# A change to a kernel

A Trainium2 kernel in Tile. Each change is traced through the code before it is run; then its result is given, and at the end why.

## The inputs

From the reference program:

~~~python
D_MODEL = 1024
BATCH = 1
SEQ = 1024
DEPTH = 1
CHUNK = 64
N_META = 16
Q_BLOCK = 128
N_PAD = Q_BLOCK - N_META
PREFIX = N_PAD + N_META
MIX_WIDTH = D_MODEL
RET_HEADS = 4
RET_DV = (MIX_WIDTH // 2) // RET_HEADS
RET_DK = RET_DV // 2
FOX_HEADS = 8
FOX_DH = (MIX_WIDTH // 2) // FOX_HEADS
D_FF = 2816
CONV_W = 3
ROPE_BASE = 10000.0
EPS = 1e-6
NEG = -1e30
RET_QK = RET_HEADS * RET_DK
RET_V = RET_HEADS * RET_DV
FOX_W = FOX_HEADS * FOX_DH
SPLIT_POINTS = (RET_QK, 2 * RET_QK, 2 * RET_QK + RET_V, 2 * RET_QK + 2 * RET_V,
                2 * RET_QK + 2 * RET_V + FOX_W, 2 * RET_QK + 2 * RET_V + 2 * FOX_W,
                2 * RET_QK + 2 * RET_V + 3 * FOX_W)
IN_WIDTH = 2 * RET_QK + 2 * RET_V + 3 * FOX_W + FOX_HEADS
kernel_name = "hymba_retention_fox_convffn_block"
_drawn_inputs = setup_inputs
def setup_inputs(seed: int = 0) -> dict:
    key = jax.random.key(seed)
    ks = jax.random.split(key, 13)
    f32 = jnp.float32
    return {
        "x": jax.random.normal(ks[0], (BATCH, SEQ, D_MODEL), f32),
        "meta_tokens": jax.random.normal(ks[1], (N_META, D_MODEL), f32),
        "attn_norm_g": 1.0 + 0.02 * jax.random.normal(ks[2], (DEPTH, D_MODEL), f32),
        "w_in": jax.random.normal(ks[3], (DEPTH, D_MODEL, IN_WIDTH), f32) * D_MODEL ** -0.5,
        "fox_forget_b": jax.random.uniform(ks[4], (DEPTH, FOX_HEADS), f32, 1.0, 5.0),
        "ret_norm_g": 1.0 + 0.02 * jax.random.normal(ks[5], (DEPTH, RET_V), f32),
        "w_out": jax.random.normal(ks[6], (DEPTH, MIX_WIDTH, D_MODEL), f32) * MIX_WIDTH ** -0.5,
        "ffn_norm_g": 1.0 + 0.02 * jax.random.normal(ks[7], (DEPTH, D_MODEL), f32),
        "w_up": jax.random.normal(ks[8], (DEPTH, D_MODEL, 2 * D_FF), f32) * D_MODEL ** -0.5,
        "conv_w": jax.random.normal(ks[9], (DEPTH, CONV_W, D_FF), f32) * CONV_W ** -0.5,
        "conv_b": 0.02 * jax.random.normal(ks[10], (DEPTH, D_FF), f32),
        "w_down": jax.random.normal(ks[11], (DEPTH, D_FF, D_MODEL), f32) * D_FF ** -0.5,
        "final_norm_g": 1.0 + 0.02 * jax.random.normal(ks[12], (D_MODEL,), f32),
    }
def setup_inputs(seed=0):
    import zlib
    import numpy as np
    out = dict(_drawn_inputs(seed))
    spreads = {}
    factors = {'attn_norm_g': 2.919,
     'ret_norm_g': 6.514,
     'ffn_norm_g': 4.136,
     'conv_b': 6.086,
     'final_norm_g': 2.891}
    for name, (base, spread) in spreads.items():
        noise = np.random.default_rng([zlib.crc32(name.encode()), seed]).standard_normal(out[name].shape)
        drawn = base * np.exp(spread * noise) if base else spread * noise
        out[name] = __import__('jax').numpy.asarray(drawn.astype(out[name].dtype))
    for name, factor in factors.items():
        out[name] = (out[name] * factor).astype(out[name].dtype)
    return out
~~~

## The kernel

This version passes the check below. Parts that the changes do not touch are left out, as marked.

~~~python
from contextlib import ExitStack, nullcontext
import numpy as np
import concourse.bass as bass
import concourse.tile as tile
from concourse import mybir
from concourse.bass import bass_isa
from concourse._compat import with_exitstack
F32 = mybir.dt.float32
F32R = mybir.dt.float32r
AF = mybir.ActivationFunctionType
ALU = mybir.AluOpType
PSUM = bass.MemoryType.PSUM
DRAM = bass.MemoryType.DRAM
P = 128
NM = 16
NF = 1024
NT = NM + NF
Q0 = 14
NQ = NT - Q0
KT = 8
# ... lines 21 to 31 left out
S_CW, S_CB, S_FB, S_END = 28, 94, 116, 124
# ... lines 33 to 50 left out
RV = 3
# ... lines 52 to 54 left out
NA = 6
NB_ = 0
RB = 2
# ... lines 58 to 72 left out
def tile_hymba_block(ctx, tc, xt, xn, wrv0, wrv1, wft, wout, wup, wdn, small, cst, rope, dtab, out):
    nc = tc.nc
    act, dve, pool, pe, sp = nc.scalar, nc.vector, nc.gpsimd, nc.tensor, nc.sync
    def f(t):
        return t.bitcast(F32)
    def mk(es, name, bufs=1, **kw):
        return es.enter_context(tc.tile_pool(name=name, bufs=bufs, reuse_waits="tile", **kw))
# ... lines 80 to 86 left out
    mix_d = [dr.tile([P, NQ], F32, name=f"mix{k}") for k in range(KT)]
    def bank(pl):
        n = names[id(pl)]
        return pl.tile([P, 512], F32, tag=n, name=n)
# ... lines 91 to 94 left out
    epsc = cp.tile([P, 1], F32, name="epsc")
# ... lines 96 to 100 left out
    def split(hi, lo, src, eng_lo):
        act.copy(hi, src)
        eng_lo.tensor_tensor(lo, src, f(hi), op=ALU.subtract)
    def rstd(d, n, src, scale, pl):
        pc, fc = (104, 10) if n == NT else (114, 9)
        ps = bank(pl)
        for c in range(fc):
            pe.matmul(ps[:pc, c:c + 1], lhsT=src[:, c::fc], rhs=ones, start=True, stop=True)
        r = cp.tile([P, 10], F32, tag="rst", name="rst", bufs=2)
        act.activation(r[:pc, :fc], ps[:pc, :fc], AF.Sqrt, bias=epsc[:pc], scale=scale)
        dve.reciprocal(r[:pc, :fc], r[:pc, :fc])
        sp.dma_start(d.rearrange("o (p c) -> (o p) c", c=fc), r[:pc, :fc])
    sp_ = mk(ctx, "st", 2)
    wa = ExitStack()
    xp = mk(wa, "xp")
    def xbuf(ci, name):
        return xp.tile([P, KT * 272 if ci == 0 else 2 * NQ], F32R, tag="x0" if ci == 0 else "xc", name=name,
                       bufs=2 if ci == 0 else 6)
    xc = [[xbuf(ci, f"x{e}{ci}")[:, :KT * (b - a)].rearrange("p (k n) -> p k n", k=KT) for e in "hl"]
          for ci, (a, b) in enumerate(zip(XG, XG[1:]))]
    def X(e, k, a, n):
        ci = max(i for i in range(4) if XG[i] <= a)
        return xc[ci][e][:, k, a - XG[ci]:a - XG[ci] + n]
# ... lines 124 to 128 left out
    def stage(nm, dt=F32):
        return sp_.tile([P, NT], dt, tag="st", name=nm)
    def load_ft(name, eng_lo, after=None):
        off = FX[name]
        hs, ls = [], []
        for half in range(2):
            raw = wf.tile([P, 512], F32, tag="raw", name="f_raw", bufs=RB)
            with tc.issue_after(after.ins) if after is not None else nullcontext():
                sp.dma_start(raw, wft[:, off + half * 512:off + (half + 1) * 512])
            h = wg.tile([P, 4, P], F32R, tag="fh", name="f_hi")
            l = wg.tile([P, 4, P], F32R, tag="fl", name="f_lo")
            split(h, l, raw.rearrange("p (a b) -> p a b", b=P), eng_lo)
            hs.append(h)
            ls.append(l)
        return hs, ls
    def proj_t(unit, chunks, t0):
        hs, ls = unit
        pss = []
        for a, n in chunks:
            pss.append(bank(pj)[:, :n])
# ... lines 149 to 153 left out
            yield pss[-1], (a, n)
# ... lines 155 to 160 left out
    def load_rv(p, wr, pool_, k):
        w = RVW[p]
        raw = pool_.tile([P, 520], F32, tag="raw", name="rv_raw", bufs=RV)
        sp.dma_start(raw[:, :w], (wrv0, wrv1)[p][:, k * w:(k + 1) * w])
        h = wr.tile([P, 520], F32R, tag="rh", name="rv_hi", bufs=8)
        l = wr.tile([P, 520], F32R, tag="rl", name="rv_lo", bufs=8)
        split(h[:, :w], l[:, :w], raw[:, :w], (dve if RVE == "dve" or (RVE == "mix" and k % 2) else pool) if p == 0 else (dve, pool)[W1[k]])
        return h, l
    def forget_gates(bb, z):
        n = 9 * NH_F
        zf = z.rearrange("p a b -> p (a b)")
        t1, t2, t3, t4 = [bb.tile([P, n], F32, tag=f"fg{i}", name=f"fg{i}") for i in range(4)]
        dve.scalar_tensor_tensor(t1, zf, -1.0, zf, op0=ALU.mult, op1=ALU.max)
        act.activation(t1, t1, AF.Exp, scale=-1.0)
        dve.tensor_scalar(t2, t1, 1.0, None, op0=ALU.add)
        dve.tensor_scalar(t3, t2, -1.0, None, op0=ALU.add)
        dve.tensor_scalar(t4, t3, 0.0, None, op0=ALU.is_equal)
        act.activation(t2, t2, AF.Ln)
        dve.tensor_tensor(t2, t2, t4, op=ALU.add)
        dve.tensor_tensor(t3, t3, t4, op=ALU.add)
        dve.reciprocal(t3, t3)
        dve.tensor_tensor(t1, t1, t3, op=ALU.mult)
        dve.tensor_tensor(t1, t1, t2, op=ALU.mult)
        dve.tensor_scalar(t2, zf, 0.0, None, op0=ALU.min)
        dve.tensor_tensor(t2, t2, t1, op=ALU.subtract)
        tri = bb.tile([P, 2 * P], F32, tag="tri", name="tri")
        sp.dma_start(tri, cst[:, P:3 * P])
        ps = bank(pq)
        pe.matmul(ps[:, :n], lhsT=tri[:, :P], rhs=t2, start=True, stop=True)
        pe.matmul(ps[:, n:2 * n], lhsT=tri[:, P:], rhs=t2, start=True, stop=True)
# ... lines 191 to 194 left out
        for j in range(1, 8):
            c = slice(NH_F * j, NH_F * (j + 1))
            dve.tensor_tensor(cp_[:, c], cp_[:, c], cp_[:, NH_F * (j - 1):NH_F * j], op=ALU.add)
        dve.tensor_tensor(cs[:, NH_F:], cs[:, NH_F:], cp_[:, :n - NH_F], op=ALU.subtract)
        pst = bank(pq)
# ... lines 200 to 209 left out
    def head_sum(h, rs_, sq, c_):
        pool.partition_all_reduce(rs_, sq, P, bass_isa.ReduceOp.add)
        sp.dma_start(ro_d[h][:, c_], rs_[0:1, :])
    def head_rstd(h):
# ... lines 214 to 216 left out
        act.activation(r[:114, :9], r[:114, :9], AF.Sqrt, bias=epsc[:114], scale=1.0 / P)
        dve.reciprocal(r[:114, :9], r[:114, :9])
        sp.dma_start(ro2, r[:114, :9])
    def retention(p, wt, ps_first):
        rw = RVW[p] - 256
        ots = [gp.tile([P, NQ], F32, tag="g", name="ot") for _ in range(2)]
        dts = []
        for s in range(2):
            dt = bk.tile([P, 514], F32, tag="dt", name="dt", bufs=2)
            sp.dma_start(dt, dtab[2 * p + s])
            dts.append(dt)
        rss = [bb.tile([P, P], F32, tag="rs", name="rs", bufs=2) for _ in range(2)]
# ... lines 229 to 233 left out
        for b in range(4):
# ... lines 235 to 241 left out
            for j in js:
# ... lines 243 to 247 left out
                else:
                    ps = bank(pj)
# ... lines 250 to 253 left out
                if p == 0:
                    dve.scalar_tensor_tensor(z[:r, j, :], ps[:r, 256:264], rj[:r, j:j + 1], sm[:r, S_FB:S_FB + 8],
                                             op0=ALU.mult, op1=ALU.add)
                cw = tb[:r, 0:128].rearrange("p (a c) -> p a c", c=32)
                sw = tb[:r, 128:384].rearrange("p (a b c) -> p a b c", b=2, c=32)
                t1 = bk.tile([P, 4, 2, 32], F32, tag="rt1", name="rt1", bufs=2)
                t2 = bk.tile([P, 4, 2, 32], F32, tag="rt2", name="rt2", bufs=2)
                dve.tensor_tensor(t1[:r], y[:r], cw.unsqueeze(2).to_broadcast([r, 4, 2, 32]), op=ALU.mult)
                dve.tensor_tensor(t2[:r, :, 0, :], y[:r, :, 1, :], sw[:, :, 0, :], op=ALU.mult)
                dve.tensor_tensor(t2[:r, :, 1, :], y[:r, :, 0, :], sw[:, :, 1, :], op=ALU.mult)
                dve.tensor_tensor(t1[:r], t1[:r], t2[:r], op=ALU.add)
                y4 = t1.rearrange("p a b c -> p a (b c)")
# ... lines 266 to 275 left out
            for nm in ("ka", "qa", "ql", "kb", "qb"):
# ... lines 277 to 282 left out
                ps = bank(pq)
# ... lines 284 to 294 left out
            for j in js:
# ... lines 296 to 298 left out
                else:
                    ps = bank(pj)
# ... lines 301 to 309 left out
            for s in range(2):
# ... lines 311 to 315 left out
                for (j, q_) in keys:
                    t0, r = TT[j]
                    n = g1 - q_
                    ps = bank(pq)
# ... lines 320 to 327 left out
                    split(sh[:r, :n], sl[:r, :n], sf[:r, :n], pool)
                    shs.append(sh)
                    sls.append(sl)
                po = bank(pv)
# ... lines 332 to 346 left out
                if b < 3:
                    pu = bank(pv)
# ... lines 349 to 356 left out
                    if b == 0:
                        dve.tensor_tensor(R[hs_], pu[hs_, 0:P], tmp[hs_], op=ALU.add)
                    else:
                        g256 = float((1.0 - 2.0 ** (-5 - h)) ** 256)
                        dve.scalar_tensor_tensor(R[hs_], R[hs_], g256, pu[hs_, 0:P], op0=ALU.mult, op1=ALU.add)
                        dve.tensor_tensor(R[hs_], R[hs_], tmp[hs_], op=ALU.add)
                    dve.tensor_tensor(R[hs_], R[hs_], pu[hs_, P:256], op=ALU.add)
# ... lines 364 to 369 left out
        def fin():
            for s in range(2):
                h = 2 * p + s
                sq = bb.tile([P, NQ], F32, tag="rsq", name="rsq") if p == 0 else stage("rsq")[:, :NQ]
                act.activation(sq, ots[s], AF.Square)
                if p == 1:
                    sqs.append(sq)
                    sp.dma_start(mix_d[h], ots[s])
                else:
                    for hf in range(2):
                        c_ = slice(hf * NQ // 2, (hf + 1) * NQ // 2)
                        rs_ = bb.tile([P, NQ // 2], F32, tag="rss", name="rss")
                        head_sum(h, rs_, sq[:, c_], c_)
# ... lines 383 to 392 left out
    sp.dma_start(sm, small)
    pool.memset(ones, 1.0)
    pool.memset(epsc, EPS)
    warm = cp.tile([P, 1], F32, name="warm")
    act.activation(warm, ones, AF.Sqrt)
# ... lines 398 to 404 left out
    for _ in range(WARM):
        pe.matmul(bank(pv), lhsT=zt[:, 0:P], rhs=zt[:, P:], start=True, stop=True)
# ... lines 407 to 412 left out
    ps_first = ([bank(pj) for _ in range(3)], [bank(pq) for _ in range(3)])
    def load_x(k, gi):
# ... lines 415 to 417 left out
        lx.append(sp.dma_start(xs, xt[:, k * NT + c0:k * NT + c1]))
        if gi == 0:
            wt0.append(load_rv(0, wr, xsp, k))
        g = sm[:, S_AG + k:S_AG + k + 1]
        act.activation(xc[gi][0][:, k, :], xs, AF.Copy, scale=g)
        dve.scalar_tensor_tensor(xc[gi][1][:, k, :], xs, g, f(xc[gi][0])[:, k, :], op0=ALU.mult, op1=ALU.subtract)
    def rt_cols(gi):
        tiles = TT[XT[gi]:XT[gi + 1]]
        n = len(tiles)
        r_ = rts[gi][:, XT[gi]:XT[gi] + n]
        for i, (t0, r) in enumerate(tiles):
            xr = xsp.tile([P, 1024], F32, tag="xr", name="xr", bufs=2)
            lx.append(sp.dma_start(xr[:r], xn[t0:t0 + r, :]))
            act.activation(xr[:r], xr[:r], AF.Square, accum_out=r_[:r, i:i + 1])
        act.activation(r_, r_, AF.Sqrt, bias=epsc, scale=1.0 / 1024)
# ... lines 433 to 447 left out
    mk_ = stage("mk")
# ... lines 449 to 452 left out
    ro_d = [dr.tile([1, NQ], F32, name=f"ro{h}") for h in range(4)]
    def norms():
# ... lines 455 to 457 left out
        ps = bank(pv)
# ... lines 459 to 466 left out
    mixg_d = [dr.tile([P, NQ], F32, name=f"mixg{h}") for h in range(7)]
    def gate(h, gt, o, late=False):
# ... lines 469 to 471 left out
        if late:
            sp.dma_start(o, ro_d[h].to_broadcast([P, NQ]))
# ... lines 474 to 477 left out
    def scale_rows(k):
        raw, rc = stage("sraw")[:, :NQ], stage("src")[:, :NQ]
        sp.dma_start(raw, mix_d[k])
        sp.dma_start(rc, ro_d[k].to_broadcast([P, NQ]))
        pool.tensor_tensor(raw, raw, rc, op=ALU.mult)
        sp.dma_start(mixg_d[k], raw)
    EARLY = 6
    units_w = ["fq0", "fk0", "fv0", "fq1", "fk1", "fv1", "rg2", "fq2", "fk2", "fv2", "rg3", "fq3", "fk3", "fv3"] + [f"wo{d}" for d in range(KT)]
    raws, wts, qst, kst = {}, {}, {}, {}
    def w_dma(u):
        if u < len(units_w):
            nm = units_w[u]
            src = wout[int(nm[2])] if nm[:2] == "wo" else wft[:, FX[nm]:FX[nm] + KT * P]
            raws[u] = []
            for hf in range(2):
                n = (NA - 4) * P if nm[:2] == "wo" and int(nm[2]) < EARLY and hf else 512
                raw = wf.tile([P, 512], F32, tag="raw", name="f_raw", bufs=RB)
                sp.dma_start(raw[:, :n], src[:, hf * 512:hf * 512 + n])
                raws[u].append((raw, n // P))
    gate(0, stage("gate")[:, :NQ], ots[0])
    fin()
    wt1 = [load_rv(1, wr, bb, k) for k in range(KT)]
    gate(1, stage("gate")[:, :NQ], ots[1])
# ... lines 501 to 537 left out
    rs_d = [dr.tile([1, NQ], F32, name=f"rs{i}") for i in range(2)]
    md = [dr.tile([2, 9 * P], F32, name=f"md{i}") for i in range(2)]
    def w_split(u):
        if u < len(units_w):
            wts[u] = []
            for raw, n in raws.pop(u):
                h = wg.tile([P, 4, P], F32R, tag="fh", name="f_hi")
                l = wg.tile([P, 4, P], F32R, tag="fl", name="f_lo")
                split(h[:, :n], l[:, :n], raw.rearrange("p (a b) -> p a b", b=P)[:, :n], dve)
                wts[u].append((h, l))
    def v_tiles(vst, p, g0, g1):
        T = bank(pT)
# ... lines 550 to 552 left out
        for a, b, r in ((g0, min(g1, 8), P), (8, g1, NT - 8 * P)):
            if a < b:
                src = T[:r, (a - g0) * P:(b - g0) * P].rearrange("p (j s e) -> p j s e", s=2, e=64)
                hi, lo = vaH[p % 2][:r, a:b, 0::2, :], vaL[p % 2][:r, a:b, 0::2, :]
                act.copy(hi, src)
                dve.tensor_tensor(lo, src, f(hi), op=ALU.subtract)
    def gate_tail(h, gt):
        o = stage("aux")[:, :NQ]
        act.activation(gt, gt, AF.Silu)
        sp.dma_start(o, ro_d[h].to_broadcast([P, NQ]))
# ... lines 563 to 571 left out
    def dense():
        late, c = [], 0
        def add(*x):
# ... lines 575 to 578 left out
        def tick():
            nonlocal c
            c += 1
            if late and c >= late[0][0]:
                late.pop(0)[1]()
                c = 0
        for u, nm in enumerate(units_w):
            kind, i_ = nm[:2], int(nm[2])
            if kind == "wo":
# ... lines 588 to 594 left out
            else:
                st = stage("vst" if kind == "fv" else "gate")
                st = st[:, :NQ] if kind == "rg" else st
            for ci, (a, n) in enumerate(chunks):
                ps = bank(pj)
                for k in range(KT):
                    w_h, w_l = (t[:, k % 4, :] for t in wts[u][k // 4])
                    for i, (w_, e) in enumerate(((w_h, 0), (w_h, 1), (w_l, 0))):
                        pe.matmul(ps[:, :n], lhsT=w_, rhs=X(e, k, t0 + a, n),
                                  start=(k == 0 and i == 0), stop=(k == KT - 1 and i == 2))
                        yield 120
# ... lines 606 to 613 left out
                if kind == "fv":
                    add((16, lambda st=st, i_=i_, g=VT[ci]: v_tiles(st, i_, *g)))
                if nm == "fv3":
                    for k in (2 * ci, 2 * ci + 1):
                        mt[k] = xbuf(ci, f"m{k}")[:, :2 * NQ].rearrange("p (i n) -> p i n", i=2)
                        if k < NA:
                            load_m(k, mt[k])
                    if ci in (1, 2):
                        add(*[(8, lambda k=k: split_m(k)) for k in (2 * ci - 2, 2 * ci - 1)])
            if kind == "rg":
                add(*[(14, g) for g in gate_tail(i_, st)])
        for _, g in late:
            yield 400
            g()
        wb_done[0] = True
        yield from fill(units_w.index("wo0"))
# ... lines 630 to 651 left out
    def max_step(h, j):
# ... lines 653 to 656 left out
        for ci, a in enumerate(range(0, w, 512)):
            n = min(512, w - a)
            last = a + n == w
            ps = bank(pS)
# ... lines 661 to 672 left out
    def max_rows(h, m2):
        s = h % 2
        T = bank(pT)
# ... lines 676 to 682 left out
    def head_units(h):
        us = []
        for ci, (qs, qn) in enumerate(CHUNKS):
            cur, w = [], 0
            for i, (t0, r) in enumerate(KTILES):
# ... lines 688 to 691 left out
                if w + n > 512:
                    us.append((h, ci, cur))
                    cur, w = [], 0
                cur.append((i, q0, n, w))
                w += n
            us.append((h, ci, cur))
        return us
    units = [u for h in range(NH_F) for u in head_units(h)]
    NU = len(units) // NH_F
    pt, po_ = {}, {}
    def part_s(t):
        h, ci, parts = units[t]
        s = h % 2
        ps = bank(pS)
# ... lines 706 to 708 left out
        for (i, q0, n, off) in parts:
# ... lines 710 to 719 left out
            else:
                spans.append([r, off, off + n])
# ... lines 722 to 731 left out
    def part_v(t):
# ... lines 733 to 735 left out
        P2 = pt.pop(t)[0]
        last_u = t + 1 == len(units) or units[t + 1][:2] != (h, ci)
        if (h, ci) not in po_:
            po_[h, ci] = bank(pO)
# ... lines 740 to 751 left out
        if h not in o_t:
            o_t[h] = fp.tile([P, NQ], F32, tag="o", name="o", bufs=2)
# ... lines 754 to 768 left out
    def norm1(h):
# ... lines 770 to 773 left out
        rc = stage("rc")[:, :NQ] if wA[0] is None else wA[0].tile([P, NQ], F32, tag="rc", name="rc", bufs=1)
        sp.dma_start(rc[HS[s]], rs_d[s].to_broadcast([64, NQ]))
        o_t[h] = (o, rc)
    def norm2(h):
        p, s = divmod(h, 2)
        h_ = HS[s]
        o, rc = o_t.pop(h)
# ... lines 781 to 786 left out
    def load_m(k, m):
        raw = f(m)[:, 1, :]
        with tc.issue_after(dup[0].ins):
            sp.dma_start(raw, mixg_d[k])
    def split_m(k):
        m = mt[k]
        split(m[:, 0, :], m[:, 1, :], f(m)[:, 1, :], dve)
    hres = [dr.tile([P, NQ], F32, name=f"hres{d}") for d in range(EARLY)]
    hst = {}
    def h_load(d):
        if d < EARLY:
            hst[d] = stage("hst")[:, :NQ] if wA[0] is None else wA[0].tile([P, NQ], F32, tag="hst", name="hst", bufs=3)
            sp.dma_start(hst[d], xt[:, d * NT + Q0:(d + 1) * NT])
    def fill(u0):
        pss = {}
        def part(d, ci, ks, first, stop):
            if first:
                pss[ci] = bank(pj)
            ps, (a, n) = pss[ci], CH_Q[ci]
            for k in ks:
                w_h, w_l = (t[:, k % 4, :] for t in wts[u0 + d][k // 4])
                for i, (w_, hl) in enumerate(((w_h, 0), (w_h, 1), (w_l, 0))):
                    pe.matmul(ps[:, :n], lhsT=w_, rhs=mt[k][:, hl, a:a + n],
                              start=(first and k == ks[0] and i == 0), stop=(stop and k == ks[-1] and i == 2))
                    yield 160
            if stop:
                dve.tensor_tensor(hst[d][:, a:a + n], ps[:, :n], hst[d][:, a:a + n], op=ALU.add)
        h_load(0)
        w_dma(u0 + 1)
        for d in range(EARLY):
            h_load(d + 1)
            if d == 0:
                yield from part(d, 0, range(4), True, False)
                yield from part(d, 1, range(4), True, False)
                split_m(4)
                split_m(5)
                yield from part(d, 0, range(4, 6), False, True)
                yield from part(d, 1, range(4, 6), False, True)
            else:
                yield from part(d, 0, range(6), True, True)
                w_split(u0 + d + 1)
                w_dma(u0 + d + 2)
                yield from part(d, 1, range(6), True, True)
# ... lines 830 to 832 left out
            yield from part(d, 2, range(6), True, True)
            sp.dma_start(hres[d], hst[d])
        w_split(u0 + EARLY + 1)
# ... lines 836 to 841 left out
    def run(upto):
        while done[0] < upto:
            c = next(dn, 0)
# ... lines 845 to 849 left out
    F = EARLY * 9 * NA * 160
# ... lines 851 to 858 left out
    with tc.manual_schedule(engines=ENG):
        for s_ in range(2):
            rs_ = fp.tile([P, NQ], F32, tag="o", name="rss", bufs=2)
            head_sum(2 + s_, rs_, sqs[s_], slice(0, NQ))
# ... lines 863 to 879 left out
        for t in range(len(units) + LAG):
            h, at = divmod(t, NU)
            if h < 7:
                want = GOAL[h] + (GOAL[h + 1] - GOAL[h]) * (at + 1) // NU
# ... lines 884 to 886 left out
            if h == 6 and at == 4:
                fqs.close()
                wA[0] = mk(fqs, "wA", side="right")
            if h == 6 and at == 4:
                m7 += [mt[7][:, 0, :], mt[7][:, 1, :]]
            if h == 6 and at == 12:
                load_m(6, mt[6])
            if h == 7 and at == 4:
# ... lines 895 to 899 left out
            if 0 < h and at == 6:
                norm1(h - 1)
            if 0 < h and at == 10:
                norm2(h - 1)
            if t < len(units):
                if h < 7:
                    if at == 0 and h > 0:
                        prep_q(h + 1)
                    if at == 1 and h > 0:
                        prep_k(h + 1)
                    for j in range(9):
                        if SPLIT[j] == at:
                            max_step(h + 1, j)
                    if at == SPLIT[8]:
                        m2 = max_end(h + 1)
                    if at == SPLIT[8] + 1:
                        max_rows(h + 1, m2)
            run(want)
            if t - LAG >= 0:
                part_v(t - LAG)
        run(1 << 50)
    fqs.close()
    fa.close()
    ef.close()
    pa, pb, pc, px = (mk(ctx, n, 2, space=PSUM) for n in ("psa", "psb", "psc", "psx"))
    names.update({id(pa): "psa", id(pb): "psb", id(pc): "psc", id(px): "psx"})
    PAIR = ((0, 514, 258, 2), (514, 512, 256, 0))
    ORD = (6, 7, 0, 1, 2, 3, 4, 5)
    SEQ = (("A11", "B11"), ("S2", "T2"), ("A12", "B21"), ("S3", "T3"), ("S1", "T1"), ("A22", "T4"), ("S4", "B22"))
    CK = (KT - NA) * P
    KH = NFT // 2
    bo, ho, hz = (ExitStack() for _ in range(3))
    b0 = mk(bo, "b0", side="right")
    h1 = mk(ho, "h1", side="right")
    wo = mk(ho, "wo", side="right")
    h0 = mk(hz, "h0", side="right")
    Hp = [(h0, h1)[p].tile([P, KT, PAIR[p][1]], F32, name=f"Hp{p}") for p in range(2)]
    hsave = [dr.tile([P, NQ], F32, name=f"hs{d}") for d in range(KT)]
    ops = [{}, {}]
    def b_tile(p, nm):
        if p == 0:
            ops[p][nm] = b0.tile([P, 2, 4, 258 if nm in ("B11", "B21") else 256], F32R, name=f"B0{nm}")
        else:
            n = 256
            t = xp.tile([P, KT * 272], F32R, tag="x0", name=f"B1{nm}", bufs=2) if nm == "B11" else \
# ... lines 945 to 959 stand in the diff
        pss = [bank((pa, pb)[di % 2]) for _ in ch]
        k0 = NA if d < EARLY else 0
        for k in range(k0, KT):
            if d < EARLY:
                w_h, w_l = (w_[:, (k - NA) * P:(k - NA + 1) * P] for w_ in w)
            else:
                w_h, w_l = (w_[:, k % 4, :] for w_ in w[k // 4])
            for i, (w_, hl) in enumerate(((w_h, 0), (w_h, 1), (w_l, 0))):
                for ps, (a, n) in zip(pss, ch):
                    pe.matmul(ps[:, :n], lhsT=w_, rhs=mt[k][:, hl, c0 + a:c0 + a + n],
                              start=(k == k0 and i == 0), stop=(k == KT - 1 and i == 2))
            if k == KT // 2:
                yield None
        yield pss, ch
    accs = [None, None]
    def rest_h(p, d, r):
        c0, cw, _, _ = PAIR[p]
        for ps, (a, n) in zip(*r):
            hsl = Hp[p][:, d, a:a + n]
            dve.tensor_tensor(hsl, ps[:, :n], hsl, op=ALU.add)
        sp.dma_start(hsave[d][:, c0:c0 + cw], Hp[p][:, d, :])
        if d == ORD[0]:
# ... lines 982 to 990 stand in the diff
        ps = bank(px)
        m = len(starts)
        for j, s_ in enumerate(starts):
            pe.matmul(ps[:, j:j + 1], lhsT=accs[p][:, s_:s_ + P], rhs=ones, start=True, stop=True)
        r = wo.tile([P, 5], F32, tag="fr", name="fr", bufs=2)[:, :m]
        act.activation(r, ps[:, :m], AF.Sqrt, bias=epsc, scale=1.0 / 1024)
        dve.reciprocal(r, r)
        dgs = []
        for j in range(m):
            dgs.append(wo.tile([P, P], F32, tag="dg", name="dg", bufs=3))
            dve.tensor_scalar(dgs[-1], idf, r[:, j:j + 1], None, op0=ALU.mult)
            if j == 2:
                yield
        pr = bank(px)
        for j in range(m):
            o_ = pr[:, j * P:(j + 1) * P] if j < 4 else ps[:, P:2 * P]
            pe.matmul(o_, lhsT=on, rhs=dgs[j], start=True, stop=True)
        yield [(pr, 0, 512)] + ([(ps[:, 2 * P - 2:2 * P], 512, 2)] if p == 0 else [])
    def build(p, prs):
# ... lines 1010 to 1015 stand in the diff
                dve.tensor_tensor(h2, h2, sm[:, S_FG:S_FG + KT].unsqueeze(2).broadcast_to([P, KT, 2]), op=ALU.mult)
                dve.tensor_tensor(h2, h2, prs[1][0].unsqueeze(1).broadcast_to([P, KT, 2]), op=ALU.mult)
            h = H_[:, d, :512]
            dve.scalar_tensor_tensor(h, h, sm[:, S_FG + d:S_FG + d + 1], prs[0][0], op0=ALU.mult, op1=ALU.mult)
        def hi(t, src):
            act.copy(t[:, 0], src)
        def lo(t, src, eng):
            eng.tensor_tensor(t[:, 1], src, f(t[:, 0]), op=ALU.subtract)
        half = lambda i, c, w=256: H_[:, 4 * i:4 * i + 4, c:c + w]
        B11, B12, B21, B22 = (half(i, c) for i in range(2) for c in (off, c2))
        def raw(nm, i, c, w):
            t = b_tile(p, nm)
            src = half(i, c, w)
# ... lines 1029 to 1041 stand in the diff
        for d in range(2, 4):
            hn(d)
# ... lines 1044 to 1065 stand in the diff
    raws = {}
    def raw_load(ft, pl):
        raws[ft] = [pl.tile([P, 2, 512], F32, tag="uraw", name="u_raw", bufs=2) for _ in range(2)]
        for hf in range(2):
            sp.dma_start(raws[ft][hf].rearrange("p a b -> p (a b)"), wup[ft, :, hf * 1024:(hf + 1) * 1024])
    srcs, units_u, first = {}, {}, {}
    def sums(ft, nm):
        r0, r1 = raws[ft]
        A = {"A11": r0[:, 0], "A21": r0[:, 1], "A12": r1[:, 0], "A22": r1[:, 1]}
        s_ = srcs.setdefault(ft, dict(A))
        t = Wr.tile([P, 512], F32, tag=nm, name=nm)
        x, y, o = {"S1": ("A21", "A22", ALU.add), "S2": ("S1", "A11", ALU.subtract),
                   "S3": ("A11", "A21", ALU.subtract), "S4": ("A12", "S2", ALU.subtract)}[nm]
        pool.tensor_tensor(t, s_[x], s_[y], op=o)
        s_[nm] = t
    def split_u(t, src, eng):
        act.copy(t[:, 0], src)
        eng.tensor_tensor(t[:, 1], src, f(t[:, 0]), op=ALU.subtract)
    def unit(ft, i):
        nm = SEQ[i][0]
        if (ft, i) in first:
            t = first[ft, i]
        else:
            t = Wu.tile([P, 2, 512], F32R, tag="unit", name="unit", bufs=5)
        split_u(t, srcs[ft][nm], dve)
        units_u[ft, i] = t
    BK = {}
    def prod(ft, i, p):
        nm = SEQ[i][1]
        n = 258 if p == 0 and i in (0, 2) else 256
        key = (ft, p, "ababcbc"[i])
        new = i in (0, 1, 4)
        if new:
            BK[key] = bank({"a": pa, "b": pb, "c": pc}[key[2]])
        ps = BK[key]
        w, o = units_u[ft, i], ops[p][nm]
        for k in range(4):
            for j, (wi, hl) in enumerate(((0, 0), (0, 1), (1, 0))):
                pe.matmul(ps[:, :n], lhsT=w[:, wi, k * P:(k + 1) * P], rhs=o[:, hl, k, :],
                          start=(new and k == 0 and j == 0), stop=(k == 3 and j == 2), skip_group_check=not new)
    s1t, ats, bts = {}, {}, {}
    def post(ft, i, p):
        c0, _, n, off = PAIR[p]
        B_ = lambda x: BK[ft, p, x][:, off if x == "a" else 0:][:, :256]
        fr = 512 * p
        if i == 0:
            s1t[p] = Wu.tile([P, 256], F32, tag=f"s1{p}", name="s1")
            act.copy(s1t[p], B_("a"))
        elif i == 1:
            if p == 0:
                ats[ft] = Wu.tile([P, NQ], F32, tag="at", name="at")
            at = ats[ft]
            dve.tensor_tensor(at[:, c0 + n:c0 + n + 256], B_("b"), s1t[p], op=ALU.add)
        elif i == 2:
# ... lines 1120 to 1126 stand in the diff
            dve.tensor_tensor(x, B_("c"), x, op=ALU.add)
        elif i == 5:
            dve.tensor_tensor(bts[ft][:, fr:fr + 256], B_("b"), s1t[p], op=ALU.add)
        else:
            x = ats[ft][:, c0 + n:c0 + n + 256]
            dve.tensor_tensor(x, B_("c"), x, op=ALU.add)
    cas, us = {}, {}
    def conv1(ft):
        at = ats[ft]
        cw = [sm[:, S_CW + 22 * i + ft:S_CW + 22 * i + ft + 1] for i in range(3)]
        ca = cas[ft] = stage("ca")[:, :NF]
        act.activation(ca, at[:, 0:NF], AF.Copy, scale=cw[0])
        dve.scalar_tensor_tensor(ca, at[:, 1:1 + NF], cw[1], ca, op0=ALU.mult, op1=ALU.add)
        dve.scalar_tensor_tensor(ca, at[:, 2:2 + NF], cw[2], ca, op0=ALU.mult, op1=ALU.add)
    u_d = {nm: dr.tile([KH, P, 512], F32, name=f"u{nm}") for nm in ("B11", "B12", "B21", "B22", "T1", "T2", "T3", "T4")}
    s_d = {nm: dr.tile([KH, P, 512], F32, name=f"w{nm}") for nm in ("S1", "S2", "S3", "S4")}
    old = {}
    def t_load(kt):
        old[kt] = po_s.tile([P, 2, 512], F32, tag="old", name="old")
        sp.dma_start(old[kt][:, 0], u_d["T1"][kt])
        sp.dma_start(old[kt][:, 1], u_d["B12"][kt])
    def conv2(ft):
        ca = cas.pop(ft)
        act.activation(ca, ca, AF.Silu, bias=sm[:, S_CB + ft:S_CB + ft + 1])
        u = us[ft] = po_s.tile([P, 2, 512], F32, tag="u", name="u", bufs=2)
        dve.tensor_tensor(u.rearrange("p a b -> p (a b)"), bts.pop(ft), ca, op=ALU.mult)
        hi = ft // KH
        kt = ft % KH
        for t_ in range(2):
            sp.dma_start(u_d[f"B{1 + hi}{1 + t_}"][kt], u[:, t_])
    def tsum(ft):
        u = us.pop(ft)
        kt = ft % KH
        def one(nm, x, y):
            tg = "T2" if nm == "T1" else nm
# ... lines 1162 to 1165 left out
        if ft < KH:
            one("T1", u[:, 1], u[:, 0])
        else:
            o = old.pop(kt)
            t2 = one("T2", u[:, 1], o[:, 0])
            one("T3", u[:, 1], o[:, 1])
            one("T4", u[:, 0], t2)
    sdt = {}
    def sd_load(ft):
        kt, hf = divmod(ft, 2)
        sdt[0] = sd_buf[:, 0:1024].rearrange("p (a b) -> p a b", a=4)
        sdt[1] = sd_buf[:, 1024:2048].rearrange("p (a b) -> p a b", a=4)
# ... lines 1178 to 1180 left out
    def sd_sum(ft):
# ... lines 1182 to 1184 left out
        pool.tensor_tensor(S1, A21, A22, op=ALU.add)
# ... lines 1186 to 1188 left out
        for nm, t in zip(("S1", "S2", "S3", "S4"), (S1, S2, S3, S4)):
            sp.dma_start(s_d[nm][kt][:, 256 * hf:256 * hf + 256], t)
    DSEQ = (("A11", "B11"), ("S2", "T2"), ("A12", "B21"), ("S3", "T3"), ("S1", "T1"), ("A22", "T4"), ("S4", "B22"))
# ... lines 1192 to 1197 left out
    def d_load(g):
        if g < 7 * KH and g not in d_raw:
            i, kt = divmod(g, KH)
            pl, tg, nb = (Wr, "uraw", 2) if g < 2 else (dp[0], "draw", 6)
            d_raw[g] = pl.tile([P, 2, 512], F32, tag=tg, name="d_raw", bufs=nb)
            for x in range(2):
                sp.dma_start(d_raw[g][:, x], d_src(DSEQ[i][x], kt))
    def d_unit():
        g, x = divmod(d_next[0], 2)
        if g >= 7 * KH:
            return
        d_next[0] += 1
        if x == 0:
            d_load(g)
        i, kt = divmod(g, KH)
        pl, nb = (Wu, 5) if g < 2 else (dp[1], 12)
        t = pl.tile([P, 2, 512], F32R, tag="unit", name="d_u", bufs=nb)
        split_u(t, d_raw[g][:, x], dve)
        d_units[g, x] = t
        if x == 1:
            d_raw.pop(g)
            if dp[0] is not None:
                d_load(g + 5)
    X = Y = None
    def d_mm(g, j, c, n, new):
        i, kt = divmod(g, KH)
        a_, b_ = d_units[g, 0], d_units[g, 1]
        ps = (X, Y)[i in (1, 3, 5)][j]
        for m, (wi, hl) in enumerate(((0, 0), (0, 1), (1, 0))):
            pe.matmul(ps[:, c:c + n], lhsT=a_[:, wi, j * P:(j + 1) * P], rhs=b_[:, hl, c:c + n],
                      start=(new and m == 0), stop=(kt == KH - 1 and m == 2), skip_group_check=i in (2, 3, 5, 6))
    wz = ExitStack()
# ... lines 1230 to 1261 stand in the diff
        rest_h(1, 7, r)
        wb.close()
        Wr = mk(wz, "Wr")
# ... lines 1265 to 1293 stand in the diff
        post(0, 0, 0)
        next(bld)
        next(bld)
        unit(0, 3)
        lastp = [(1, 0)]
        for x, (i, p) in enumerate([(2, 0), (3, 0), (4, 0), (0, 1), (1, 1), (5, 0), (2, 1), (6, 0),
                                    (3, 1), (4, 1), (5, 1), (6, 1)]):
            prod(0, i, p)
            post(0, *lastp.pop())
            next(bld, None)
            if x == 0:
                unit(0, 4)
            if x == 3:
                unit(0, 5)
            if x == 4:
                unit(0, 6)
            if x == 7:
                for _ in bld:
                    pass
                ho.close()
                po_ = mk(bo, "po", side="right")
                raw_load(1, po_)
                sums(1, "S1")
                sums(1, "S2")
            if x >= 9:
                unit(1, x - 9)
            if x == 10:
                sums(1, "S3")
            lastp.append((i, p))
        po_s = po_
        sd_load(0)
        for ft in range(1, NFT):
            pl = (Wr, po_s)
            for i in range(7):
# ... lines 1328 to 1330 left out
                if (pf, pi) == (0, 6):
                    post(0, *lastp.pop())
# ... lines 1333 to 1346 left out
                if i == 5:
                    sd_sum(ft - 1)
                    sd_load(ft)
                g = 7 * ft + i + LA
                if g < 7 * NFT:
                    unit(*divmod(g, 7))
                else:
                    d_unit()
                if ft + 1 < NFT:
                    if i in (3, 4, 6):
                        sums(ft + 1, {3: "S1", 4: "S2", 6: "S3"}[i])
        post(NFT - 1, 6, 0)
        post(NFT - 1, 6, 1)
        conv1(NFT - 1)
        conv2(NFT - 1)
        tsum(NFT - 1)
        sd_sum(NFT - 1)
        bo.close()
        do = ExitStack()
        dp[0] = mk(do, "dr", side="right")
        dp[1] = mk(do, "du", side="right")
        for g in range(2, 6):
            d_load(g)
        H2 = [xp.tile([P, 2 * NQ], F32, tag="xc", name=f"H{i}", bufs=6)[:, :2 * NF].rearrange("p (a n) -> p a n", a=2)
              for i in range(4)]
        H = [H2[d % 4][:, d // 4] for d in range(KT)]
        H0, H1 = slice(0, 512), slice(512, NF)
        X = [bank(pl) for pl in (pa, pa, pc, pc)]
        Y = [bank(pl) for pl in (pb, pb, px, px)]
        s1d = {}
        def d_post(i, j):
# ... lines 1378 to 1384 stand in the diff
                    pool.tensor_tensor(H[d][:, c], H[d][:, c], s1d[j], op=ALU.add)
                return
            for d, c in {1: [(j, H1)], 2: [(j, H0)], 3: [(4 + j, H1)], 4: [(4 + j, H1)], 5: [(4 + j, H0)]}[i]:
                dve.tensor_tensor(H[d][:, c], ps, H[d][:, c], op=ALU.add)
        es = None
        acs = {}
        def sq_add(ci, d):
            c0, n = FCH[ci]
            hsl = H[d][:, c0:c0 + n]
            if ci not in acs:
                acs[ci] = es.tile([P, n], F32, name=f"ac{ci}")
                act.activation(acs[ci], hsl, AF.Square)
            else:
                sq = es.tile([P, 512], F32, tag="sq4", name="sq4", bufs=4)[:, :n]
                act.activation(sq, hsl, AF.Square)
                (pool if ci == 0 else dve).tensor_tensor(acs[ci], acs[ci], sq, op=ALU.add)
        prd = {}
        def f_norm(ci):
            c0, n = FCH[ci]
            m = n // P
            ps = (pb, px)[ci % 2].tile([P, 512], F32, tag=("psb", "psx")[ci % 2], name="nps")
            for j in range(m):
                pe.matmul(ps[:, j:j + 1], lhsT=acs[ci][:, j * P:(j + 1) * P], rhs=ones, start=True, stop=True)
            r = es.tile([P, 4], F32, tag="fr", name="fr", bufs=3)[:, :m]
            act.activation(r, ps[:, :m], AF.Sqrt, bias=epsc, scale=1.0 / 1024)
            dve.reciprocal(r, r)
            pr = (pb, px)[ci % 2].tile([P, 512], F32, tag=("psb", "psx")[ci % 2], name="pr")[:, :n]
            for j in range(m):
                dg = es.tile([P, P], F32, tag="dg", name="dg", bufs=4)
                dve.tensor_scalar(dg, idf, r[:, j:j + 1], None, op0=ALU.mult)
                pe.matmul(pr[:, j * P:(j + 1) * P], lhsT=on, rhs=dg, start=True, stop=True)
# ... lines 1416 to 1437 left out
        for g in range(7 * KH):
# ... lines 1439 to 1467 left out
            for _ in range(3):
                if d_next[0] < 2 * (g + 5):
                    d_unit()
        for hf in range(2):
            for j in range(4):
# ... lines 1473 to 1475 left out
                dve.tensor_tensor(hsl, X[j][:, 256 * hf:256 * hf + 256], hsl, op=ALU.add)
# ... lines 1477 to 1486 left out
def _tables():
# ... lines 1488 to 1495 left out
    for p in range(2):
        ws = [gam[2 * p + s] ** (t - blk0) for s in range(2)]
        ws += [gam[2 * p + s] ** (blk0 + 256 - t) * 0.125 for s in range(2)]
        cw = np.stack([w[:, None] * cos for w in ws], 1)
        sw = np.stack([np.stack([-w[:, None] * sin, w[:, None] * sin], 1) for w in ws], 1)
        row = np.concatenate([cw.reshape(NT, 128), sw.reshape(NT, 256)], 1)
# ... lines 1502 to 1509 left out
        same = (k // 64) == (q // 64)
# ... lines 1511 to 1519 left out
def _pack(inputs):
# ... lines 1521 to 1530 left out
    wo = a["w_out"][0].reshape(8, P, 8, P).transpose(2, 1, 0, 3).reshape(8, P, 1024)
# ... lines 1532 to 1538 left out
    ar = {"xt": xt.reshape(P, -1), "xn": np.concatenate([a["meta_tokens"], a["x"][0]], 0), "wrv0": rv[0], "wrv1": rv[1], "wft": wft, "wout": wo, "wup": wu, "wdn": wd, "small": sm,
          "cst": cst, "rope": rope, "dtab": dtab}
    return {k: np.ascontiguousarray(x) for k, x in ar.items()}
def kernel(**inputs):
# ... lines 1543 to 1547 left out
    o = nc.dram_tensor("out_0_dram", (NF, NF), F32, kind="ExternalOutput").ap()
# ... lines 1549 to 1552 left out
    return np.ascontiguousarray(got.T).reshape(1, NF, NF)
~~~

## The check

Each version is built for the chip and then run in the instruction-level simulator with its race detector on. The run must end, and the outputs must be finite and agree with the reference within bounds. A version can fail by a data race, a semaphore race, a deadlock, NaN or inf, wrong values, a read of memory that it has not written, or a refusal by the build. The simulator fills memory that was never written with NaN and refuses most reads of bytes that still belong to an earlier tile. Tile gives a tile its slot at its first write; tiles of one tag take their slots in the order in which the code first writes them, while other ready work may be reordered; a deadlock over slots is found when the kernel is built.

## Change 1, to the kernel above

~~~diff
--- before.py
+++ after.py
@@ -945,15 +945,13 @@
                 xp.tile([P, 2 * NQ], F32R, tag="xc", name=f"B1{nm}", bufs=6)
             ops[p][nm] = t[:, :8 * n].rearrange("p (h k n) -> p h k n", h=2, k=4)
         return ops[p][nm]
-    wo_raw = {}
+    w6 = [wo.tile([P, 2, CK], F32R, name=f"wo6{d}") for d in range(EARLY)]
     def load_w(d):
-        wo_raw[d] = wo.tile([P, CK], F32, name=f"wo_raw{d}")
+        wo_raw[d] = wo.tile([P, CK], F32, tag="er", name="wo_raw", bufs=3)
         sp.dma_start(wo_raw[d], wout[d][:, NA * P:])
     def split_w(d):
-        wh = wo.tile([P, CK], F32R, tag="eh", name="wo_h", bufs=2)
-        wl = wo.tile([P, CK], F32R, tag="el", name="wo_l", bufs=2)
-        split(wh, wl, wo_raw[d], pool)
-        return wh, wl
+        split(w6[d][:, 0], w6[d][:, 1], wo_raw.pop(d), pool)
+    wo_raw = {}
     def rest_mm(p, di, d, w):
         c0, cw, _, _ = PAIR[p]
         ch = [(0, 258), (258, 256)] if p == 0 else [(0, 512)]
@@ -982,9 +980,9 @@
             accs[p] = stage("acc")[:, :cw] if p == 0 else f(xp.tile([P, KT * 272], F32R, tag="x0", name="acc1", bufs=2)[:, :512])
             act.activation(accs[p], Hp[p][:, d, :], AF.Square)
         else:
-            sq = stage("sq3")[:, :cw] if p == 0 else bank(pc)
+            sq = stage("sq3")[:, :cw]
             act.activation(sq, Hp[p][:, d, :], AF.Square)
-            (dve, pool)[p == 0].tensor_tensor(accs[p], sq, accs[p], op=ALU.add)
+            pool.tensor_tensor(accs[p], sq, accs[p], op=ALU.add)
     on = wo.tile([P, P], F32, name="on")
     def norm(p):
         starts = [0, 128, 256, 384] + ([386] if p == 0 else [])
@@ -1010,6 +1008,7 @@
         c0, cw, n, off = PAIR[p]
         H_ = Hp[p]
         c2 = cw - 256
+        tt = []
         def hn(d):
             if d == 0 and p == 0:
                 h2 = H_[:, :, 512:514]
@@ -1029,13 +1028,16 @@
             hi(t, src)
             lo(t, src, pool)
         def tsub(nm, x, y):
-            v = stage(nm)[:, :1024].rearrange("p (k n) -> p k n", k=4)
+            if not tt or (p == 0 and nm == "T3"):
+                tt.append(xp.tile([P, 2 * NQ], F32, tag="xc", name="tt", bufs=6) if p == 0 else sd_buf)
+            v = tt[-1][:, :1024] if nm in ("T1", "T3") else tt[-1][:, 1024:2048]
+            v = v.rearrange("p (k n) -> p k n", k=4)
             dve.tensor_tensor(v, x, y, op=ALU.subtract)
             return v
         def tput(nm, v):
             t = b_tile(p, nm)
             hi(t, v)
-            lo(t, v, dve)
+            return lambda: lo(t, v, dve)
         for d in range(2):
             hn(d)
         yield
@@ -1044,22 +1046,37 @@
         raw("B11", 0, 0, n)
         yield
         T1 = tsub("T1", B12, B11)
-        hn(4)
-        yield
-        for d in range(5, 8):
+        for d in range(4, 8):
             hn(d)
         yield
         T2 = tsub("T2", B22, T1)
-        tput("T2", T2)
+        t2 = tput("T2", T2)
+        raw("B21", 1, 0, n)
         yield
-        raw("B21", 1, 0, n)
-        tput("T1", T1)
-        yield
-        T3 = tsub("T3", B22, B12)
-        tput("T3", T3)
-        yield
-        T4 = tsub("T4", B21, T2)
-        tput("T4", T4)
+        if p == 0:
+            T3 = tsub("T3", B22, B12)
+            t2()
+            yield
+            t3 = tput("T3", T3)
+            t1 = tput("T1", T1)
+            T4 = tsub("T4", B21, T2)
+            t4 = tput("T4", T4)
+            yield
+            t3()
+            yield
+            t1()
+            yield
+            t4()
+        else:
+            t1 = tput("T1", T1)
+            t2()
+            t1()
+            yield
+            T3 = tsub("T3", B22, B12)
+            tput("T3", T3)()
+            yield
+            T4 = tsub("T4", B21, T2)
+            tput("T4", T4)()
         yield
         raw("B22", 1, c2, 256)
         yield
@@ -1120,7 +1137,7 @@
             act.copy(ats[ft][:, c0:c0 + n], BK[ft, p, "a"][:, :n])
         elif i == 3:
             if p == 0:
-                bts[ft] = Wu.tile([P, NF], F32, tag="bt", name="bt")
+                bts[ft] = stage("bt")[:, :NF]
             dve.tensor_tensor(bts[ft][:, fr + 256:fr + 512], B_("b"), s1t[p], op=ALU.add)
         elif i == 4:
             x = bts[ft][:, fr + 256:fr + 512]
@@ -1230,32 +1247,38 @@
     LA = 3
     with tc.manual_schedule(engines=ENG):
         pool.memset(on, 1.0)
-        small = [d for d in ORD if d < EARLY] * 2
-        for d in small[:EARLY]:
+        for d in range(3):
             load_w(d)
-        ew = [split_w(small.pop(0)) for _ in range(2)]
+        for d in range(2):
+            split_w(d)
         def h_loads(p):
             c0, cw, _, _ = PAIR[p]
             for d in ORD:
                 sp.dma_start(Hp[p][:, d, :], hres[d][:, c0:c0 + cw] if d < EARLY else
                              xt[:, d * NT + Q0 + c0:d * NT + Q0 + c0 + cw])
         def wo_w(d):
-            return ew.pop(0) if d < EARLY else wts[units_w.index(f"wo{d}")]
+            return (w6[d][:, 0], w6[d][:, 1]) if d < EARLY else wts[units_w.index(f"wo{d}")]
         h_loads(0)
         for di, d in enumerate(ORD):
             *_, r = rest_mm(0, di, d, wo_w(d))
-            if d < EARLY:
-                ew.append(split_w(small.pop(0)))
+            if di < 4:
+                split_w(di + 2)
+                if di < 3:
+                    load_w(di + 3)
             rest_h(0, d, r)
+            if di == 0:
+                act.activation(warm, epsc, AF.Sqrt)
             if di == 1:
                 h_loads(1)
-        *_, r = rest_mm(1, 0, 6, wo_w(6))
+        mm = rest_mm(1, 0, 6, wo_w(6))
+        next(mm)
         nrm = norm(0)
         next(nrm)
+        r = next(mm)
+        mm = rest_mm(1, 1, 7, wo_w(7))
+        bld = build(0, next(nrm))
+        next(mm)
         rest_h(1, 6, r)
-        mm = rest_mm(1, 1, 7, wo_w(7))
-        next(mm)
-        bld = build(0, next(nrm))
         r = next(mm)
         next(bld)
         next(bld)
@@ -1265,29 +1288,27 @@
         raw_load(0, Wr)
         for di, d in enumerate(ORD[2:], 2):
             *_, r = rest_mm(1, di, d, wo_w(d))
-            if small:
-                ew.append(split_w(small.pop(0)))
             next(bld, None)
-            if di == 4:
-                next(bld)
             rest_h(1, d, r)
             if di == 3:
                 sums(0, "S1")
                 sums(0, "S2")
                 fu = xp.tile([P, 2 * NQ], F32R, tag="xc", name="fu", bufs=6)[:, :2048].rearrange("p (i h n) -> p i h n", i=2, h=2)
                 first.update({(0, i): fu[:, i] for i in range(2)})
+            if di == 4:
                 unit(0, 0)
-        for _ in bld:
-            pass
         hz.close()
         Wu = mk(wz, "Wu")
         prod(0, 0, 0)
+        unit(0, 1)
         nrm = norm(1)
         next(nrm)
-        unit(0, 1)
+        next(bld)
         sums(0, "S3")
         sums(0, "S4")
         prod(0, 1, 0)
+        for _ in bld:
+            pass
         bld = build(1, next(nrm))
         sd_buf = xp.tile([P, KT * 272], F32, tag="x0", name="sd", bufs=2)
         unit(0, 2)
@@ -1378,7 +1399,7 @@
             ps = (X, Y)[i in (1, 3, 5)][j]
             if i == 0:
                 if j % 2 == 0:
-                    s1d[j] = Wu.tile([P, NF], F32, tag="bt", name="s1d") if j else Wu.tile([P, NQ], F32, tag="at", name="s1d")
+                    s1d[j] = stage("s1d")[:, :NF] if j else Wu.tile([P, NQ], F32, tag="at", name="s1d")
                     s1d[j], s1d[j + 1] = s1d[j][:, 0:512], s1d[j][:, 512:1024]
                 act.copy(s1d[j], ps)
                 for d, c in ((j, H1), (4 + j, H0), (4 + j, H1)):
~~~

### Trace

1. The diff, hunk by hunk.
- wo pool: six `wo6{d}` [P,2,256] F32R tiles replace six raw tiles and the `eh`/`el` pairs; raw becomes tag `er`, 3 slots.
- `rest_h`: p=1 `sq3` moves from `bank(pc)` to `stage`, and the add moves to `pool`.
- `build`: T1 to T4 move from `stage` to two `xc` tiles (p=0) or `sd_buf` (p=1); low halves are deferred by lambdas; yields are rearranged.
- `bts` and `s1d[2]` move from Wu tag `bt` to `stage`.
- Driver: `split_w`/`load_w` order, a `warm` Sqrt, the `rest_mm`/`norm` interleave, and the draining of `bld`, which moves below `hz.close()`.

2. wo weights. `load_w(0..2)` fills the three `er` slots, then `split_w(0)` and `split_w(1)` run. At di=0 come `split_w(2)` and `load_w(3)`; at di=2, `split_w(4)` and `load_w(5)`; at di=3, `split_w(5)`. Load 3 needs slot 0, whose reads are the split already issued. d=0 is first used at di=2, because ORD starts 6, 7. Each w6 half is written before any matmul and serves both p passes, and `ho` closes only at x=7. This closes.

3. `rest_h`. For p=1 `sq3` is SBUF, so `pool` may read it; the Trainium skill's PSUM page bars GpSimd from PSUM only. The `st` tag has two slots: acc of p=0 holds one until `norm(0)`, and each `sq3` frees the other. `norm(0)` is issued before the first p=1 `sq3`. acc1 takes an `x0` slot at `rest_h(1, 6, r)`; k=0..4 of `rest_mm(1, 1, 7)` are already issued, so mt[0] and mt[1] have no later reader. This closes.

4. `rest_mm` as a generator. For d=6, k0=0 and `yield None` falls at k=4. The first `next(mm)` gives None, and `r = next(mm)` gives the pair. The same holds for d=7. The returned values match their use.

5. T tiles, p=0. T1 is tt[0][:1024] and T2 is tt[0][1024:2048]. T3 opens a second tile and T4 takes its upper half, so nothing is overwritten. The width is 2052, enough for 2048. First writes on `xc` after mt[2..7] run tt1 (di=2), tt2 (di=4, before `unit(0, 0)`), fu, then B1 T2, B21, T1, T3, T4, B22. tt1 meets slots freed by mt[2..5]. The last, B22, needs one of the earlier holders gone, fu at the latest: fu's final reader is `prod(0,1,1)` at x=4, and B22 is written at x=5. No cycle appears.

6. T tiles, p=1. T3 overwrites T1's half of `sd_buf` after `t1()`. T4 = B21 − T2 is written exactly over T2 after `t2()`. `sd_buf` is assigned before the first `next(bld)`. On `x0` the order is acc1, B1 B11, `sd_buf`; acc1's last reader is in `norm(1)`, already issued. `sd_load(0)` comes after the drain at x=7. This closes.

7. `bts` in `stage`. In the old code `bt` had one Wu slot, so `conv2(ft)` had to precede the next `post(ft+1,3,0)` on VectorE. With two `st` slots, bt and ca fit. `s1d[2]` comes after the last `conv2`; lines 1416 to 1437 are left out.

8. Yields of build(0), counted: 1 after hn 0–1; 2 after B11; 3 after T1 and hn 4–7; 4 after T2 and B21; 5 after T3 and `t2()`; 6 after T4's high half; 7 after `t3()`; 8 after `t1()`; 9 after `t4()`; 10 after `raw("B22", 1, c2, 256)`. The driver takes two, then one per di=2..7, reaching 8. The old body had 9 yields and took 2+6+1, then drained before the close.

9. Does anything in h0 remain to be read after `hz.close()`? `t4()` reads tt2, in xp. `raw("B22", ...)` reads `H_[:, 4:8, 258:514]` with `H_ = Hp[0]`, an h0 tile. It now runs in `for _ in bld`, after `hz.close()` and `Wu = mk(wz, "Wu")`. So two engines, ACT for hi and Pool for lo, access a tile whose pool has ended and whose space has been offered to Wu.

10. Is that space really reused? Bytes per partition with Wu open: xp 66752, st 8320, b0 57472, h1 16384, wo 17472 (12288+3072+512+64+1536), Wr 16384, Wu 26656 (20480+2048+4128): 209440, plus the constants pool. The SBUF page gives about 208 KiB, 212992. Without Wu and with h0 (16448) the sum is 199232, leaving under 13760, so Wu must reach into h0's range. Net growth over the old layout is 5120 − 4096 = 1024 B. Printed constants (sm, idf, rst, ones, epsc, warm) add about 1232, giving 210672. It fits on what is printed, by about 2.3 KB; other constants are left out.

11. Does a line protect the late read? Wu's first write is `unit(0, 2)`, after the drain, because units 0 and 1 use `fu`. The bytes are therefore still intact in issue order. No printed line keeps h0 open, though: the tile is used outside its pool's lifetime. If releases gather all accessors, the later ones included, the values survive; if the close ends the tile, the access is refused when traced.

12. Weighing. Slots, shapes, operand placement and the product order all close. The one certain irregularity is the B22 read of `Hp[0]` after `hz.close()`, met on every schedule while the kernel is being built. The forecast is a build refusal, with a pass as the main alternative.

Verdict before the run: the build refuses it (chance of passing: 36 in 100).

### Result

The version passed the check.

## Why change 1 passed

A near version deadlocked:

~~~text
DeadlockException: Deadlock detected!
Tile wo_raw_7581 (needed by I-7600, InstDMACopy from kernel.py::951) is waiting for a slot of tag 'xc' of pool 'xp' (bufs=6); all of that tag's slots are held by m2_6222, m3_6224, m4_6303, m5_6305, m6_6386, m7_6387.
If the tiles on a line above must be live at the same time, raise bufs= for their tag or give some of them another tag.
  line 1552, in kernel: with tile.TileContext(nc, schedule_with_timeline_sim=True) as tc:
~~~

From that version to this one (the hunks that bear on the fault; 5 others are left out):

~~~diff
--- before.py
+++ after.py
@@ -946,10 +946,11 @@
             ops[p][nm] = t[:, :8 * n].rearrange("p (h k n) -> p h k n", h=2, k=4)
         return ops[p][nm]
-    w6 = [xp.tile([P, 2 * NQ], F32R, tag="xc", name=n_, bufs=6)[:, :EARLY * CK].rearrange("p (d c) -> p d c", d=EARLY)
-          for n_ in ("wo_raw", "wo_h", "wo_l")]
+    w6 = [wo.tile([P, 2, CK], F32R, name=f"wo6{d}") for d in range(EARLY)]
     def load_w(d):
-        sp.dma_start(f(w6[0][:, d]), wout[d][:, NA * P:])
+        wo_raw[d] = wo.tile([P, CK], F32, tag="er", name="wo_raw", bufs=3)
+        sp.dma_start(wo_raw[d], wout[d][:, NA * P:])
     def split_w(d):
-        split(w6[1][:, d], w6[2][:, d], f(w6[0][:, d]), pool)
+        split(w6[d][:, 0], w6[d][:, 1], wo_raw.pop(d), pool)
+    wo_raw = {}
     def rest_mm(p, di, d, w):
         c0, cw, _, _ = PAIR[p]
@@ -1232,5 +1248,5 @@
     with tc.manual_schedule(engines=ENG):
         pool.memset(on, 1.0)
-        for d in range(EARLY):
+        for d in range(3):
             load_w(d)
         for d in range(2):
@@ -1242,5 +1258,5 @@
                              xt[:, d * NT + Q0 + c0:d * NT + Q0 + c0 + cw])
         def wo_w(d):
-            return (w6[1][:, d], w6[2][:, d]) if d < EARLY else wts[units_w.index(f"wo{d}")]
+            return (w6[d][:, 0], w6[d][:, 1]) if d < EARLY else wts[units_w.index(f"wo{d}")]
         h_loads(0)
         for di, d in enumerate(ORD):
@@ -1248,4 +1264,6 @@
             if di < 4:
                 split_w(di + 2)
+                if di < 3:
+                    load_w(di + 3)
             rest_h(0, d, r)
             if di == 0:
~~~

The near version put the six blocks' small weights into three `xc` tiles of `xp`. Its message says `wo_raw_7581`, needed by a DMA copy, waits while m2 to m7 hold all six slots. The code explains why they cannot leave first. `rest_mm` reads `mt[k]` from `k0 = NA if d < EARLY else 0`, so m2 to m5 are needed until `rest_mm(1, 1, 7, wo_w(7))`, and m6 and m7 until the last `rest_mm`. The loads come before the first of these products, and the product of d=0 at di=2, which needs the split weights, comes before those last readers on TensorE, whose order `manual_schedule(engines=ENG)` keeps. The weights thus wait for slots whose last readers stand behind them.

The line that prevents this is `w6 = [wo.tile([P, 2, CK], F32R, name=f"wo6{d}") for d in range(EARLY)]`, with raw on tag `er`. Neither asks for `xc`. The three `er` slots turn over: `load_w(3)` follows `split_w(0)`, `load_w(4)` follows `split_w(1)`, and `load_w(5)` follows `split_w(2)`. Block 0 is split before its first use at di=2.

The late `raw("B22", 1, c2, 256)` after `hz.close()` also holds: Tile's release depends on all accessors, and Wu's first write, `unit(0, 2)`, comes after the drain.

On a chip. No chip run of this version is shown, and a pass in the simulator leaves that open.

The trace in hindsight. Step 12 went wrong: it took for a build refusal the late read that step 11 had left open. The read of `Hp[0]` after `hz.close()` is real: eight yields are consumed before the close, a ninth by `next(bld)`, and B22 runs in the drain. Step 11 offered two rules, release by all accessors or refusal at the close, and step 12 took the second, which no printed line supports. The description of Tile gives the first: a tile's release depends on all its accessors, and slots are allocated in the scheduling stage.

Step 11's own facts already showed intact bytes: `first.update({(0, i): fu[:, i] for i in range(2)})` keeps units 0 and 1 out of Wu. Step 12's "certain irregularity" was therefore no fault. How the close orders the reuse in general is not run beyond this pass.

Step 2 closed the `er` reuse correctly but never said why the weights' pool matters against `mt`. Step 5's `xc` order and step 10's byte sums hold on recount.

To carry over. When a change lets a tile be read after its pool closes, check whether the next pool's first write comes after that read, since Tile's release follows all accessors. When weights move between pools, check that no slot they need is held by tiles whose last reader uses those weights or stands, in an engine's kept order, behind a product that uses them.
